# A change to a kernel

A Trainium2 kernel in raw Bass. Each change is traced through the code before it is run; then its result is given, and at the end why.

## The inputs

From the reference program:

~~~python
D_MODEL = 1024
BATCH = 1
SEQ = 128
DEPTH = 2
DEC_BATCH = 1
DEC_SEQ = 512
PAST_LEN = 128
GRID_W = 64
N_EVEN = (DEPTH + 1) // 2
N_ODD = DEPTH // 2
A_DIM = D_MODEL // 2
A_GROUPS = 4
A_GROUP_DIM = A_DIM // A_GROUPS
CHUNK = 128
B_DIM = D_MODEL // 2
B_CONV = 31
C_DIM = D_MODEL // 2
C_HEAD_DIM = 64
C_HEADS = C_DIM // C_HEAD_DIM
DECAY_LORA = 64
ICLR_LORA = 64
GATE_LORA = 128
GN_EPS = 64e-5
HEAD_DIM = 64
D_HEADS = (D_MODEL // 2) // HEAD_DIM
D_KV_HEADS = 2
D_Q_DIM = D_HEADS * HEAD_DIM
D_KV_DIM = D_KV_HEADS * HEAD_DIM
ROPE_AXIS_DIM = HEAD_DIM // 2
ROPE_THETA = 10000.0
Q_BLOCK = 128
D_FF = 2816
FFN_CONV = 3
EPS = 1e-6
kernel_name = 'hybrid_dit_gmlp_conformer_rwkv7_gqa_step'
~~~

The reference program's inputs, by name, type and shape:

~~~text
x_prompt: float32 [1, 128, 1024]
x_sample: float32 [1, 512, 1024]
cache_k: float32 [1, 1, 128, 2, 64]
cache_v: float32 [1, 1, 128, 2, 64]
state_wkv_fwd: float32 [1, 1, 8, 64, 64]
state_wkv_bwd: float32 [1, 1, 8, 64, 64]
c: float32 [1, 1024]
c_ctx: float32 [1024]
mod_w: float32 [2, 1024, 6144]
mod_b: float32 [2, 6144]
norm1_g: float32 [2, 1024]
norm2_g: float32 [2, 1024]
w_out: float32 [2, 1024, 1024]
ffn_up: float32 [2, 1024, 5632]
ffn_conv_w: float32 [2, 3, 5632]
ffn_conv_b: float32 [2, 5632]
ffn_down: float32 [2, 2816, 1024]
final_g: float32 [1024]
ab_w_in: float32 [1, 1024, 2048]
a_vnorm_g: float32 [1, 512]
a_vnorm_b: float32 [1, 512]
a_ws: float32 [1, 4, 128, 128]
a_bs: float32 [1, 4, 128]
b_conv_w: float32 [1, 31, 512]
b_conv_b: float32 [1, 512]
b_norm_g: float32 [1, 512]
cd_w_in: float32 [1, 1024, 2304]
c_mu_rkv: float32 [1, 3, 512]
c_mu_wag: float32 [1, 3, 1024]
c_w0: float32 [1, 2, 512]
c_w1: float32 [1, 2, 1024, 64]
c_w2: float32 [1, 2, 64, 512]
c_a0: float32 [1, 2, 512]
c_a1: float32 [1, 2, 1024, 64]
c_a2: float32 [1, 2, 64, 512]
c_g1: float32 [1, 1024, 128]
c_g2: float32 [1, 128, 512]
c_k_k: float32 [1, 512]
c_k_a: float32 [1, 512]
c_r_k: float32 [1, 8, 64]
c_ln_g: float32 [1, 512]
c_ln_b: float32 [1, 512]
d_q_g: float32 [1, 64]
d_k_g: float32 [1, 64]
~~~

## The kernel

This version passes the check below. Parts that the changes do not touch are left out, as marked.

~~~python
from contextlib import ExitStack
import itertools
import numpy as np
import concourse.bass as bass
from concourse import mybir
from concourse.alu_op_type import AluOpType as ALU
F32 = mybir.dt.float32
F32R = mybir.dt.float32r
ACT = mybir.ActivationFunctionType
AX = mybir.AxisListType
P = 128
D = 1024
KD = D // P
CTX, LAT = 128, 512
T = CTX + LAT
# ... lines 16 to 25 left out
KF = FF // P
EPS = 1e-6
GN_EPS = 64e-5
HD = 64
HP = 4
C = 64
NC = T // C
NCC = CTX // C
# ... lines 34 to 42 left out
PAR = {}
def _fields():
    at = 0
# ... lines 46 to 56 left out
M_O1, M_O2, M_EYE, M_LEVEL = 0, 6 * C, 12 * C, 13 * C
MASKS_0, MASKS_1 = 18 * C, 7 * C
class Steps:
# ... lines 60 to 70 left out
    def wait(self, but=0):
        if self.turn is None:
            self.eng.wait_ge(self.sem, self.n - but)
        else:
            self.eng.wait_ge(self.sem, self.turn * self.per + self.n - but)
def build(nc, io):
    ctx = ExitStack()
    with ctx:
# ... lines 79 to 88 left out
        eps_c = sb("eps_c", [P, 24])
# ... lines 90 to 92 left out
        rs = sb("rs", [P, T])
        arena_at = -(-nc.sbuf_base // 32) * 32
        arena = sb("arena", [P, ARENA])
        ps = ctx.enter_context(nc.psum_tensor("ps", [P, 8, 512], F32))
# ... lines 97 to 122 left out
        gate = sem("gate")
# ... lines 124 to 150 left out
        def product_of_parts(base, s, ks, k_all, hi, lo, halves=BY_HALF, first=0, end=None):
            wh, wl = tile_parts(base, s)
            for h, (a, b) in enumerate(halves):
                for kk in ks:
# ... lines 155 to 159 left out
                    last = nc.tensor.matmul(out, wl[:, m], hi[:, kk, t], start=False, stop=(kk == (k_all - 1 if end is None else end)))
# ... lines 161 to 188 left out
        def parts_act(act, base, n, use=None, then=None, st=None, per=0):
# ... lines 190 to 198 left out
            for s in range(2):
                if then is not None:
# ... lines 201 to 203 left out
        def parts_pool(pool, base, n, then=None, use=None):
# ... lines 205 to 209 left out
            if then is not None:
# ... lines 211 to 289 left out
        def mod_dve(dve, st, turn):
# ... lines 291 to 294 left out
            bias = par[:, PAR["mod_b"] + 48 * layer + KD * i:PAR["mod_b"] + 48 * layer + KD * (i + 1)]
            for v in range(2):
                st(nc.vector.tensor_tensor(mod[:, KD * i:KD * (i + 1), v].rearrange("p (q b) -> p q b", q=TURN), cols[:, :, :, v],
                                           bias.rearrange("p (q b) -> p q b", q=TURN), ALU.add))
# ... lines 299 to 310 left out
        def warm(act, f):
            cell = next(warm_cells)
            nc.scalar.activation(eps_c[:, cell:cell + 1], eps_c[:, 0:1], f)
        def square_act(act, o, a):
            return nc.scalar.activation(o, a, ACT.Square)
        def root_act(act, turn, n, eps):
            warm(act, ACT.Sqrt)
            act.wait_ge(sum_ready, turn + 1)
            nc.scalar.activation(rs[:, :].rearrange("p (a b) -> p a b", a=2), pair(2), ACT.Sqrt, bias=eps_c[:, eps:eps + 1],
                                 scale=1.0 / (n * P)).then_inc(root_ready, 1)
# ... lines 321 to 334 left out
        def last_parts_pool(pool, base, n, turn, then):
# ... lines 336 to 344 left out
            if then is not None:
# ... lines 346 to 357 left out
        def xa_hi_of(act, stage, k):
# ... lines 359 to 361 left out
            for a, b, v in GROUPS:
                last = nc.scalar.activation(xa_hi[:, k, 2 + a:2 + b], x[:, k, a:b], ACT.Identity, scale=amul[:, n, k, v:v + 1])
# ... lines 364 to 398 left out
        def rms_dve(dve, st, turn):
            dve.wait_ge(root_ready, turn + 1)
            st(nc.vector.reciprocal(rs[:, :], rs[:, :]))
# ... lines 402 to 406 left out
        def adaln_act(act, turn, n, hi):
            mod, amul = mods[turn], amuls[turn]
            for k in range(KD):
                if k in BY_ACT:
                    at = len(BY_ACT) * turn + BY_ACT.index(k) + 1
                    act.wait_ge(xn_ready, at)
                    for a, b, v in GROUPS:
                        last = nc.scalar.activation(h[:, k, a:b], h[:, k, a:b], ACT.Identity, scale=amul[:, n, k, v:v + 1],
                                                    bias=mod[:, 3 * KD * n + k, v:v + 1])
# ... lines 416 to 440 left out
        def source_lo(eng, who, turn, a, hi, lo, ks):
            for k in ks:
                eng.wait_ge(src_hi, turn + k + 1)
                eng.tensor_tensor(lo[:, k, :], a[:, k, :], hi[:, k, :], ALU.subtract).then_inc(src_lo[who], 1)
        def normed_dve(dve, st, k):
            ins = nc.vector.tensor_tensor(h[:, k, :], x[:, k, :], rs[:, :], ALU.mult)
# ... lines 447 to 461 left out
        def residual_of(dve, base, at, i, s):
            mod = mods[0 if base < cd["qk"] else 1]
            have(dve, base, i, s)
            for n, (a, b, v) in enumerate(CUTS):
# ... lines 466 to 532 left out
        def ab_pe(pe):
# ... lines 534 to 603 left out
            for n, js in enumerate(((34, 35), (36, 37), (38,), (39,))):
# ... lines 605 to 629 left out
        def ab_act(act, st):
# ... lines 631 to 666 left out
            nc.scalar.activation(lnmv[:, :, 1], lnmv[:, :, 1], ACT.Sqrt, bias=eps_c[:, 0:1]).then_inc(std_ready, 1)
# ... lines 668 to 679 left out
            for k in range(KA):
# ... lines 681 to 683 left out
                nc.scalar.activation(ycat[:, KA + k, :], ycat[:, KA + k, :], ACT.Silu,
                                     scale=pcol("b_norm", k)).then_inc(yb_ready, 1)
# ... lines 686 to 702 left out
        def ab_dve(dve, st):
# ... lines 704 to 791 left out
            for k in range(KA):
                for a, b, v in GROUPS:
                    last = nc.vector.tensor_tensor(ycat[:, KA + k, a:b], conv[:, k, a + PAD * v:b + PAD * v], rs[:, a:b], ALU.mult)
# ... lines 795 to 851 left out
        def ffn_act(act, st, layer):
            warm(act, ACT.Silu)
            for half in range(2):
                base, n0 = ffn[layer, half, "up"], KF * layer + KH * half
                cw, cb = PAR["conv_w"] + 6 * KF * layer + KH * half, PAR["conv_b"] + 2 * KF * layer + KH * half
                def use(i, s):
                    act.wait_ge(drained[s], i + (base + 2))
                    for a, b, v in GROUPS:
                        last = nc.scalar.activation(up[:, s, 1 + a + v:1 + b + v], up[:, s, 1 + a + v:1 + b + v], ACT.Identity,
                                                    bias=shift_of[:, s, v:v + 1])
                    st(last)
                    st.wait()
                    nc.scalar.activation(yv[:, s, :], up[:, s, 1:FFU - 1], ACT.Identity,
                                         scale=par[:, bass.ds(i + (cw + 2 * KF + s * KF), 1)],
                                         bias=par[:, bass.ds(i + (cb + s * KF), 1)]).then_inc(mid_ready, 1)
# ... lines 867 to 882 left out
        def ffn_dve(dve, st, layer):
# ... lines 884 to 886 left out
            for half in range(2):
# ... lines 888 to 894 left out
                with dve.Fori(0, KH) as i:
                    st.loop(i, 2)
                    for s in range(2):
                        have(dve, up_base, i, s)
                        nc.vector.tensor_copy(shift_of[:, s, :], ps[:, 2 * s, 0:2])
                        for a, b, v in CUTS:
                            at = 2 if a < HALF else -HALF
                            last = nc.vector.tensor_tensor(up[:, s, 1 + a + v:1 + b + v], ps[:, 2 * s + a // HALF, at + a:at + b],
                                                           rs[:, a:b], ALU.mult)
# ... lines 904 to 946 left out
        lw, la, lg = region(32000, T), region(32640, T), region(33280, T)
# ... lines 948 to 995 left out
        def cd_pe(pe):
# ... lines 997 to 1005 left out
            def query_sums(q):
                squared(2 + q)
                pe.wait_ge(hroot_ready, 1)
                for t in range(NT):
                    at = 2 * (NT * q + t)
                    last = nc.tensor.matmul(ps[:, 4, at:at + 2], hsq[q % 2][:, t * P:(t + 1) * P], head_ones[:, 0:P:HD],
# ... lines 1012 to 1070 left out
        def cd_act(act):
            base = cd["qk"]
            def shifted_key(j):
                n = QK_OF[j]
                act.wait_ge(drained[j], base + 2)
                for a, b, v in GROUPS:
                    last = nc.scalar.activation(qk[:, n, a:b], qk[:, n, a:b], ACT.Identity, bias=shift_of[:, j, v:v + 1])
# ... lines 1078 to 1080 left out
            def shifted_h(k):
                mod = mods[1]
                act.wait_ge(xn_ready, len(BY_ACT) + k + 1)
                for a, b, v in GROUPS:
                    last = nc.scalar.activation(h[:, k, a:b], h[:, k, a:b], ACT.Identity, bias=mod[:, k, v:v + 1])
# ... lines 1086 to 1088 left out
            def evict(j):
# ... lines 1090 to 1092 left out
                nc.scalar.activation(halves_of(qk[:, n, :]), pair(s), ACT.Identity, scale=pcol("qk_g", n))
                act.wait_ge(hsum_ready, j - 1)
                nc.scalar.activation(halves_of(hsq[s]), pair(s), ACT.Square).then_inc(drained[s], 1)
            def key_root(j):
                act.wait_ge(hsum_ready, j + 1)
                nc.scalar.activation(halves_of(hrs[j]), pair(2 + j), ACT.Sqrt, bias=eps_c[:, 0:1], scale=1.0 / HD).then_inc(hroot_ready, 1)
# ... lines 1099 to 1120 left out
            nc.scalar.activation(rstd, ps[:, 4, 0:HEADS * NT], ACT.Sqrt, bias=eps_c[:, 4:5]).then_inc(hroot_ready, 1)
            lora(0, lw, ACT.Tanh)
            lora(1, la, ACT.Copy)
            lora(2, lg, ACT.Sigmoid)
# ... lines 1125 to 1130 left out
            act.dma_start(io["new_k"], qk[0:HD, KA:KA + 2, 0:CTX]).then_inc(out_done, 16)
# ... lines 1132 to 1141 left out
        def cd_dve(dve, st):
# ... lines 1143 to 1167 left out
            def scaled_h(k):
                for a, b, v in GROUPS:
                    last = nc.vector.scalar_tensor_tensor(out=h[:, k, a:b], in0=x[:, k, a:b], scalar=amuls[1][:, 0, k, v:v + 1],
                                                          in1=rs[:, a:b], op0=ALU.mult, op1=ALU.mult)
                last.then_inc(xn_ready, 1)
            def scaled_key(j):
                have(dve, cd["qk"], 0, j)
                nc.vector.tensor_copy(shift_of[:, j, :], ps[:, 2 * j, 0:2])
                for a, b, v in CUTS:
                    at = 2 if a < HALF else -HALF
                    last = nc.vector.tensor_tensor(qk[:, QK_OF[j], a:b], ps[:, 2 * j + a // HALF, at + a:at + b], rs[:, a:b], ALU.mult)
# ... lines 1179 to 1189 left out
            for n, name in enumerate(("w0", "a0")):
# ... lines 1191 to 1211 left out
        def cd_pool(pool):
# ... lines 1213 to 1223 left out
            for dst, name in ((scan_w, "scan_w"), (inits, "state")):
# ... lines 1225 to 1230 left out
            pool.memset(mask01[:, 0:T:C], 0.0).then_inc(ones_ready, 1)
# ... lines 1232 to 1251 left out
        def attn_pe(pe):
# ... lines 1253 to 1273 left out
            def half(n):
                half_tile(n // 2, n % 2)
# ... lines 1276 to 1279 left out
            def score(n):
# ... lines 1281 to 1292 left out
                rows = [slice(HD * e, HD * e + HD) for e in range(2)]
# ... lines 1294 to 1310 left out
            def output(n):
                blk, t = n // NT, n % NT
                vcols = slice(HD * (blk // 2), HD * (blk // 2) + HD)
# ... lines 1314 to 1318 left out
                for b in range(len(values[0])):
                    for e in range(2):
                        last = nc.tensor.matmul(middle(n, P, 2 * P)[HD * e:HD * e + HD, :], values[e][b], probT[:, e, b, :],
# ... lines 1322 to 1345 left out
        def attn_act(act):
            base = cd["rkv"]
            def evict(j):
# ... lines 1349 to 1355 left out
                nc.scalar.activation(halves_of(rkv[:, m, :]), pair(0), ACT.Identity, scale=keep_mu[:, m:m + 1]).then_inc(drained[s], 1)
                if j + 2 < RKV_TILES:
                    tile_hi(act, base, i + 1, s)
            def expo(n):
# ... lines 1360 to 1362 left out
                for e in range(2):
                    slot, w = prob_slot(n, e), P if n % NT == 0 else T
                    nc.scalar.activation(prob[:, slot, 0:w], view(n, e), ACT.Exp, bias=srow[:, slot, 0:1],
                                         scale=rstd[:, 2 * n + e:2 * n + e + 1], accum_out=srow[:, slot, 1:2]).then_inc(e_ready, 1)
# ... lines 1367 to 1374 left out
            def key_square(m):
# ... lines 1376 to 1378 left out
                nc.scalar.activation(ksq[m % 2], rkv[:, KA + m, :], ACT.Square, scale=pcol("k_k", m)).then_inc(ksq_ready, 1)
            def key_root(m):
                act.wait_ge(ksum_ready, m + 1)
                nc.scalar.activation(halves_of(krs[m]), pair(0), ACT.Sqrt, bias=eps_c[:, 2:3]).then_inc(kroot_ready, 1)
# ... lines 1383 to 1482 left out
            st.wait()
        ones_ready = sem("ones_ready")
        def kk_norm_dve(dve, st, n):
            st(nc.vector.scalar_tensor_tensor(out=kk[:, n, :], in0=rkv[:, KA + n, :], scalar=pcol("k_k", n), in1=krs[n],
                                              op0=ALU.mult, op1=ALU.mult))
        HC = NC // 2
        RING = 4
        UNITS = [(o, d) for o in range(HP) for d in range(2)]
        LAST = len(UNITS) - 1
        END = len(UNITS)
        LATS = NC - NCC
        LEVELS = 6
        CROSSED = 4
        TRIPLES = [(0, 2), (4, 6), (2, 4), (6, 8), (8, NC)]
        LAST_TRIPLE = (2, 4)
        PAIRED = [(0, CROSSED), (CROSSED, 8), (8, NC)]
        SINGLES = [(0, HC), (HC, NC)]
        HALVES = [(0, HC), (HC, NC)]
# ... lines 1501 to 1510 stand in the diff
                out += [("GT%d" % k, "act", (0, 1))] if k < LEVELS - 1 else []
                out += [("XT%d" % k, "act", (0, 1))] if k > 1 else []
                if k == 1 and prep:
                    out += [("rate", "act", (0, 1))]
                if k == 2 and d == 0 and tail:
# ... lines 1516 to 1523 stand in the diff
            if name == "AE" or name[:2] == "XT" or (name[0] == "G" and name[1] != "T"):
                return HELD[name[0]] + g
            return None
        entry, at_position = {}, {}
        def number_entries():
# ... lines 1529 to 1537 stand in the diff
            todo += [(END, [("gate", "act", (0, 1)), ("mean", "dve", (0, 1)), ("var", "act", (0, 1))])]
            for n, names in todo:
                for name, who, banks in names:
                    for g in banks:
                        add((n, name, g), who)
        number_entries()
        emptied = {"act": sem("emptied_act"), "dve": sem("emptied_dve")}
        filled = sem("filled")
        lt_ready, x0_ready, xt0_ready, eye_ready = sem("lt_ready"), sem("x0_ready"), sem("xt0_ready"), sem("eye_ready")
        scan_ready, exp_ready = sem("scan_ready"), sem("exp_ready")
        a_ready, key_scale_ready, kd_ready, b_ready = sem("a_ready"), sem("key_scale_ready"), sem("kd_ready"), sem("b_ready")
        bonus_part, bonus_ready = sem("bonus_part"), sem("bonus_ready")
        norm_ready, scaled_y, affine_y, bonus_y = sem("norm_ready"), sem("scaled_y"), sem("affine_y"), sem("bonus_y")
        abr_ready, k_ready = sem("abr_ready"), sem("k_ready")
        step_made, step_read, y_made, y_read = sem("step_made"), sem("step_read"), sem("y_made"), sem("y_read")
        first_kr = sem("first_kr")
        first_in, sw_in, fin_out, tail_sq = sem("first_in"), sem("sw_in"), sem("fin_out"), sem("tail_sq")
        def blocks(at, count):
            return region(at, NC, count, C)
        ARIKB = [blocks(15360 + 3200 * d, 5) for d in range(2)]
        A, R, I, K, B = range(5)
        SPB, ANX = blocks(21760, 3), blocks(23680, 3)
        XT_, Y_ = blocks(25600, 1), blocks(26240, 1)
        AE, RM, QK = blocks(26880, 2), blocks(28160, 2), blocks(29440, 2)
        Vt_ = blocks(30720, 1)
        states = region(31360, LATS, C)
        gends = region(31872, 2, 16)
        scan_w = region(33920, HP, 3 * P)
        fins = region(35456, len(UNITS), C)
        inits = region(35968, len(UNITS), C)
        def scan_mask(n, w):
            at = slice(n, n + w)
            if n < MASKS_0:
                assert n + w <= MASKS_0
                return masks_0[:, at]
            return masks_1[:, n - MASKS_0:n - MASKS_0 + w]
        def spread(m, count):
            return m.unsqueeze(1).to_broadcast([m.shape[0], count, m.shape[1]])
        def flat(a):
            return a.rearrange("p c b m -> p c (b m)")
        def per_chunk(a):
            return a.rearrange("p (c t) -> p c t", t=C)
        def bank_of(key, w, chunks):
            b = held_bank(key)
            return ps[:, entry[key][3] % RING if b is None else b, 0:w * chunks].rearrange("p (c m) -> p c m", m=w)
        def triple_bank(key):
            return bank_of(key, 3 * C, 2)
        def paired_bank(key):
            a, b = PAIRED[key[2]]
            return bank_of(key, 2 * C, b - a)
        def single_bank(key):
            a, b = SINGLES[key[2]]
            return bank_of(key, C, b - a)
        def half_bank(key):
            return ps[:, entry[key][3] % RING, 0:HALF]
        def by_chunk(bank):
            return bank.rearrange("p (c m) -> p c m", m=C)
# ... lines 1595 to 1597 left out
        def half(a, g):
            return a[:, g * HALF:(g + 1) * HALF]
        def head(e):
            return slice(HD * e, HD * e + HD)
# ... lines 1602 to 1607 left out
        def factor(k):
            return ANX[:, :, 2, :] if k % 2 == 0 else Y_[:, :, 0, :]
        def turned_gram(k):
            return SPB[:, :, 0, :] if k == 0 else QK[:, :, 0, :]
        def lat_order(d):
            return list(range(NCC, NC)) if d == 0 else list(range(NC - 1, NCC - 1, -1))
        def ctx_order(d):
            return [0, 1] if d == 0 else [1, 0]
        ROUNDS = LATS - 1
        STEPS_READ = ROUNDS + 2
        def lat_state(n, q):
            return inits[:, n, :] if q == 0 else states[:, q - 1, :]
        ctx_state = states[:, LATS - 1, :]
        class Waits:
            def __init__(self, eng):
                self.eng, self.top = eng, {}
            def __call__(self, s, value):
                if value > self.top.get(s.name, 0):
                    self.eng.wait_ge(s, value)
                    self.top[s.name] = value
        def empty(wait, key):
# ... lines 1629 to 1634 stand in the diff
        def decay_and_rate_pe(wait, n, which):
            o, d = UNITS[n + 1]
            at, src = (0, lw) if which == "decay" else (P, la)
            for g in range(2):
                round_pe(wait, (n, which, g), scan_w[head(d), o, at:at + P], src[head(d)])
        def scan_pe(pe):
            wait = Waits(pe)
            def need(*keys):
                for key in keys:
                    wait(emptied[entry[key][1]], entry[key][2])
            def products(key, bank, chunks, lhs, rhs):
                empty(wait, key)
                a, b = chunks
                for c in range(a, b):
                    for e in range(2):
                        last = nc.tensor.matmul(bank[head(e), c - a, :], lhs(head(e), c), rhs(head(e), c), start=True, stop=True)
                last.then_inc(filled, 1)
            def one(a, b):
                return lambda r, c: a[r, c, b, :]
            def some(a, b0, b1):
                return lambda r, c: flat(a[:, :, b0:b1, :])[r, c, :]
# ... lines 1656 to 1658 left out
            def triples(n, name, gs, step, lhs, rhs):
                for g in gs:
                    key, (a, b) = (n, name, g), TRIPLES[g]
                    if step == 0:
                        empty(wait, key)
                    for e in range(2):
                        last = nc.tensor.matmul(triple_bank(key)[side(e, a), step, :], lhs(head(e), a + step), rhs(head(e), a + step),
# ... lines 1666 to 1668 left out
            def straight_and_crossed(n, name, k, lhs, rhs):
# ... lines 1670 to 1672 left out
                for c in range(HC):
                    for g, key in enumerate(keys):
# ... lines 1675 to 1680 left out
            def step(n, k):
# ... lines 1682 to 1689 left out
                if 1 < k < LEVELS:
                    need(*((n, "GT%d" % (k - 1), g) for g in range(2)))
                if k < LEVELS:
                    straight_and_crossed(n, "G%d", k, gt, m)
                if k < LEVELS - 1:
# ... lines 1695 to 1698 left out
                if k > 2:
                    need(*((n, "XT%d" % (k - 1), g) for g in range(2)))
                if k > 1:
                    straight_and_crossed(n, "XT%d", k, m, xt)
            def round_of(key, lhs, src):
                round_pe(wait, key, lhs, src)
# ... lines 1705 to 1709 left out
            def chain(n, r):
# ... lines 1711 to 1714 left out
                for c, s in pairs:
                    need((n, "RM", c // CROSSED))
                    last = added(N_banks, c, RM[:, c, 1, :], s, False)
                last.then_inc(step_made, 1)
            def outputs(n):
                d = UNITS[n][1]
                wait(step_read, STEPS_READ * (n + 1))
                for q, c in enumerate(lat_order(d)):
                    added(W_banks, c, lat_state(n, q), RM[:, c, 0, :], False)
                added(W_banks, ctx_order(d)[1], ctx_state, RM[:, ctx_order(d)[1], 0, :], False).then_inc(y_made, 1)
            def unit(n):
                o, d = UNITS[n]
                prep, tail, before = n < LAST, o > 0, n - 1 if n else None
                F = ARIKB[d]
                def beside(r):
                    if before is not None and r < ROUNDS:
                        chain(before, r)
                wait(abr_ready, 3 * n + 3)
                def o1(gs, step):
                    triples(n, "O1", gs, step, one(F, B), some(F, A, K))
                def o2(gs, step):
# ... lines 1736 to 1753 stand in the diff
                beside(4)
                o2((2, 3), 0)
                beside(5)
                o2((2, 3), 1)
                beside(6)
                o2((4,), 0)
                o2((4,), 1)
                if before is not None:
                    outputs(before)
                if prep:
                    decay_and_rate_pe(wait, n, "decay")
                step(n, 1)
                if prep:
                    decay_and_rate_pe(wait, n, "rate")
                step(n, 2)
                if d == 0 and tail:
                    for g in range(2):
                        round_of((n, "mean", g), head_ones, ycat1[:, o - 1, :])
# ... lines 1772 to 1776 left out
                else:
                    wait(bonus_ready, o + 1)
                    for g in range(2):
                        round_of((n, "bonus", g), head_ones, rkv[:, KA + o, :])
                step(n, 4)
                step(n, 5)
                K_R, AE_P = some(F, R, K), some(SPB, 1, 3)
                QKS, RMS = [(n, "QK", g) for g in range(3)], [(n, "RM", g) for g in range(3)]
                def of_keys(g, c, start):
                    for e in range(2):
                        last = nc.tensor.matmul(paired_bank(QKS[g])[head(e), c - PAIRED[g][0], :], F[head(e), c, K, :], K_R(head(e), c),
                                                start=start, stop=False, skip_group_check=True)
                    return last
                def of_solved(g, c):
                    for e in range(2):
                        last = nc.tensor.matmul(paired_bank(QKS[g])[head(e), c - PAIRED[g][0], :], AE[side(e, c), c, 1, :],
                                                AE_P(side(e, c), c), start=False, stop=True, skip_group_check=True)
                    if c == PAIRED[g][1] - 1:
                        last.then_inc(filled, 1)
                def of_state(g, c):
                    for e in range(2):
                        last = nc.tensor.matmul(paired_bank(RMS[g])[head(e), c - PAIRED[g][0], :], AE[side(e, c), c, 0, :],
                                                AE_P(side(e, c), c), start=True, stop=True)
                    if c == PAIRED[g][1] - 1:
                        last.then_inc(filled, 1)
                def new_values(c):
                    if c in (0, 4, 8):
                        need(QKS[c // 4])
                    added(N_banks, c, QK[:, c, 1, :], Vt_[:, c, 0, :], c % HC == 0)
                    added(W_banks, c, Vt_[:, c, 0, :], QK[:, c, 0, :], c % HC == 0)
                def keys_of(g):
                    empty(wait, QKS[g])
                    for c in range(*PAIRED[g]):
                        last = of_keys(g, c, c == PAIRED[g][0])
                    return last
                keys_of(1).then_inc(first_kr, 1)
                step(n, 6)
                keys_of(0)
                for g, chunks in enumerate(PAIRED):
                    need((n, "XT6", 0 if g == 0 else 1))
                    key = (n, "AE", g)
                    products(key, paired_bank(key), chunks, one(XT_, 0), some(ANX, 0, 2))
                keys_of(2).then_inc(first_kr, 1)
                need((n, "AE", 0), (n, "AE", 1))
                wait(first_kr, 2 * n + 1)
                for c in range(4):
                    of_solved(0, c)
                    of_solved(1, c + 4)
                empty(wait, RMS[0])
                of_state(0, 0)
                need((n, "AE", 2))
                wait(first_kr, 2 * n + 2)
                for c in (1, 2):
# ... lines 1830 to 1835 stand in the diff
                    of_state(1, c + 4)
                    new_values(c)
                empty(wait, RMS[2])
# ... lines 1839 to 1847 stand in the diff
            wait(sw_in, 32)
            wait(eye_ready, 2)
            for n in range(len(UNITS)):
                unit(n)
            need((LAST, "RM", 2))
            for r in range(ROUNDS):
                chain(LAST, r)
            for g in range(2):
                round_of((END, "gate", g), scan_w[:, HP - 1, 2 * P:3 * P], lg)
            outputs(LAST)
            wait(y_read, len(UNITS))
            for g in range(2):
                round_of((END, "mean", g), head_ones, ycat1[:, HP - 1, :])
            wait(tail_sq, HP)
            for g in range(2):
                round_of((END, "var", g), head_ones, rkv[:, HP - 1, :])
            wait(emptied["act"], entry[END, "var", 1][2])
            wait(emptied["dve"], entry[END, "mean", 1][2])
        def take_act(wait, key, out, src, f=ACT.Copy, **how):
            wait(filled, entry[key][0] + 1)
            nc.scalar.activation(out, src, f, **how).then_inc(emptied["act"], 1)
        def decay_and_rate_act(wait, n, which):
            o, d = UNITS[n + 1]
            i, dst = (0, wbuf) if which == "decay" else (1, abuf)
            for g in range(2):
                take_act(wait, (n, which, g), half(dst, g), half_bank((n, which, g)), ACT.Tanh, scale=0.5,
                         bias=bias_half[:, i, KA * d + o:KA * d + o + 1])
        def exp_of(wait, n, part):
            if n > LAST:
# ... lines 1877 to 1881 left out
            if part == 1:
                nc.scalar.activation(e2buf, gbuf, ACT.Exp, scale=-1.0).then_inc(exp_ready, 1)
            if part == 2:
                nc.scalar.activation(gbuf, gbuf, ACT.Exp).then_inc(exp_ready, 1)
        def scan_act(act):
            wait = Waits(act)
            def take_bank(key, out, src, f=ACT.Copy, **how):
                take_act(wait, key, out, src, f, **how)
            def singles(n, name, out):
                for g, (a, b) in enumerate(SINGLES):
                    take_bank((n, name, g), out[:, a:b, :], single_bank((n, name, g)))
            def turned(n, k):
                singles(n, "GT%d" % k, turned_gram(k))
            def inverse(n, k):
                singles(n, "XT%d" % k, XT_[:, :, 0, :])
            def key_scale(n):
                o = UNITS[n][0]
                wait(a_ready, n)
                nc.scalar.activation(kdbuf, abuf, ACT.Identity, bias=keep_ka[:, o:o + 1],
                                     scale=pcol("k_a", o)).then_inc(key_scale_ready, 1)
            def tail_affine(p):
                wait(scaled_y, p + 1)
                nc.scalar.activation(ycat1[:, p, :], ycat1[:, p, :], ACT.Identity, bias=pcol("ln_b", p),
                                     scale=pcol("ln_g", p)).then_inc(affine_y, 1)
# ... lines 1906 to 1919 stand in the diff
                if d == 1:
                    wait(y_made, n)
                    nc.scalar.activation(halves_of(ycat1[:, o, :]), both_W, ACT.Copy).then_inc(y_read, 1)
                if prep:
                    decay_and_rate_act(wait, n, "rate")
                turned(n, 2)
                inverse(n, 2)
                turned(n, 3)
                inverse(n, 3)
                if d == 0:
                    singles(n, "Vt", Vt_[:, :, 0, :])
                exp_of(wait, n + 1, 0)
                turned(n, 4)
                if prep:
                    key_scale(n + 1)
                inverse(n, 4)
                exp_of(wait, n + 1, 1)
                inverse(n, 5)
                exp_of(wait, n + 1, 2)
                inverse(n, 6)
                for g, (a, b) in enumerate(PAIRED):
                    key = (n, "AE", g)
                    take_bank(key, flat(AE)[:, a:b, :], paired_bank(key), scale=-1.0)
                if d == 1 and tail:
                    tail_affine(o - 1)
                if d == 0 and tail:
# ... lines 1946 to 1952 stand in the diff
                nc.scalar.activation(y1_hi[:, n, :], ycat1[:, Y1_OF[n], :], ACT.Copy).then_inc(src_hi, 1)
# ... lines 1954 to 1960 stand in the diff
        last_gate = rkv[:, 0, :]
        last_y = sem("last_y")
        class UnitStart:
            def __init__(self, dve, st, wait):
                self.dve, self.st, self.wait = dve, st, wait
            def scanned(self, n):
                dve, st, wait = self.dve, self.st, self.wait
                d = UNITS[n][1]
                wait(emptied["act"], entry[n - 1, "decay", 1][2])
                st(nc.vector.tensor_scalar(wbuf, wbuf, -0.5 * E_HALF, -0.5 * E_HALF, ALU.mult, ALU.add))
                st.wait()
                way = slice(None, None, 1 if d == 0 else -1)
                st(nc.vector.tensor_tensor_scan(gbuf[:, way], mask01[:, :], wbuf[:, way], 0.0, ALU.mult, ALU.add))
            def scanned_before(self, n):
                dve, st, wait = self.dve, self.st, self.wait
                st.wait()
                nc.vector.tensor_tensor(wbuf, gbuf, wbuf, ALU.subtract).then_inc(scan_ready, 1)
            def rates(self, n):
                dve, st, wait = self.dve, self.st, self.wait
                wait(emptied["act"], entry[n - 1, "rate", 1][2])
# ... lines 1981 to 1996 left out
            def a_b_r(self, n):
                dve, st, wait = self.dve, self.st, self.wait
                o, d = UNITS[n]
                F = ARIKB[d]
                wait(exp_ready, 3 * n + 1)
                nc.vector.tensor_tensor(F[:, :, A, :], per_chunk(kk[:, o, :]), per_chunk(wbuf), ALU.mult).then_inc(abr_ready, 1)
                wait(exp_ready, 3 * n + 2)
                wait(b_ready, n + 1)
                nc.vector.tensor_tensor(F[:, :, B, :], per_chunk(abuf), per_chunk(e2buf), ALU.mult).then_inc(abr_ready, 1)
                wait(exp_ready, 3 * n + 3)
                nc.vector.tensor_tensor(F[:, :, R, :], per_chunk(rkv[:, o, :]), per_chunk(gbuf), ALU.mult).then_inc(abr_ready, 1)
                st(nc.vector.tensor_copy(gends[:, n % 2, 0:NC], gbuf[:, (C - 1 if d == 0 else 0):T:C]))
        def scan_dve(dve, st):
            wait = Waits(dve)
            ahead = UnitStart(dve, st, wait)
            def take_bank(key, out, in1, src, op=ALU.mult):
                wait(filled, entry[key][0] + 1)
                nc.vector.tensor_tensor(out, src, in1, op).then_inc(emptied["dve"], 1)
# ... lines 2015 to 2021 stand in the diff
                    key = (n, "G%d" % k, g)
                    take_bank(key, factor(k)[:, a:b, :], spread(scan_mask(M_LEVEL + (2 * k + d) * C, C), b - a), single_bank(key))
            def chain(n, r):
                d = UNITS[n][1]
                lat, ctx_ = lat_order(d), ctx_order(d)
                def step(c, out):
                    nc.vector.tensor_scalar(out, N_banks[c // HC][:, c % HC, :], gends[:, n % 2, c:c + 1], None,
                                            ALU.mult).then_inc(step_read, 1)
                wait(step_made, ROUNDS * n + r + 1)
                step(lat[r], lat_state(n, r + 1))
                if r < NCC:
                    step(ctx_[r], ctx_state if r == 0 else fins[:, n, :])
            def y_add(n):
                o = UNITS[n][0]
                y = halves_of(ycat1[:, o, :])
                wait(y_made, n + 1)
                wait(y_read, n)
                nc.vector.tensor_tensor(y, y, both_W, ALU.add).then_inc(y_read, 1)
            def tail_bonus(n, p):
                k = rkv[:, KA + p, :]
                for g in range(2):
                    key = (n, "bonus", g)
                    take_bank(key, half(k, g), half(rkv[:, 2 * KA + p, :], g), half_bank(key))
            def tail_mean(n, p):
                y = ycat1[:, p, :]
                wait(y_read, 2 * p + 2)
                for g in range(2):
                    key = (n, "mean", g)
                    wait(filled, entry[key][0] + 1)
                    nc.vector.scalar_tensor_tensor(out=half(y, g), in0=half_bank(key), scalar=-1.0 / HD, in1=half(y, g), op0=ALU.mult,
                                                   op1=ALU.add).then_inc(emptied["dve"], 1)
            def root_part(n, part):
                wait(emptied["act"], entry[n, "var", 1][2])
                a = rs[:, part * (T // 4):(part + 1) * (T // 4)]
                return nc.vector.reciprocal(a, a)
            def tail_gate(n, p):
                wait(bonus_y, p + 1)
                for g in range(2):
                    y = half(ycat1[:, p, :], g)
                    key = (n, "gate", g)
                    take_bank(key, y, y, half_bank(key))
            def unit(n):
                o, d = UNITS[n]
                prep, tail = n < LAST, o > 0
                def beside(r):
                    if n and r < ROUNDS:
                        chain(n - 1, r)
                def root(part):
                    if d == 1 and tail:
                        ins = root_part(n, part)
                        if part == 3:
                            ins.then_inc(norm_ready, 1)
                for g in range(len(TRIPLES)):
                    triple(n, "O1", g, SPB, M_O1 + 3 * C * d)
                    if g == 0 and n:
                        st.wait()
                    beside(g)
# ... lines 2079 to 2087 stand in the diff
                if d == 0 and tail:
                    tail_mean(n, o - 1)
                factor_of(n, 3)
# ... lines 2091 to 2104 stand in the diff
                if n < KA - 1:
                    kk_norm_dve(dve, st, n + 1)
# ... lines 2107 to 2119 stand in the diff
            st.wait()
            for r in range(ROUNDS):
                chain(LAST, r)
            y_add(LAST)
            tail_mean(END, HP - 1)
            y, bonus = ycat1[:, HP - 1, :], rkv[:, KA + HP - 1, :]
            wait(emptied["act"], entry[END, "gate", 1][2])
            wait(emptied["dve"], entry[LAST, "bonus", 1][2])
            wait(emptied["dve"], entry[END, "mean", 1][2])
            st(nc.vector.scalar_tensor_tensor(out=bonus, in0=bonus, scalar=pcol("ln_b", HP - 1), in1=last_gate, op0=ALU.add, op1=ALU.mult))
            st.wait()
            st(nc.vector.scalar_tensor_tensor(out=last_gate, in0=y, scalar=pcol("ln_g", HP - 1), in1=last_gate, op0=ALU.mult, op1=ALU.mult))
            for part in range(4):
                st(root_part(END, part))
            st.wait()
            wait(tail_sq, HP)
            st(nc.vector.tensor_tensor(y, last_gate, rs[:, :], ALU.mult))
            st.wait()
            nc.vector.tensor_tensor(y, y, bonus, ALU.add).then_inc(last_y, 1)
        def scan_pool(pool, st):
# ... lines 2140 to 2145 left out
            eye = scan_mask(M_EYE, C)
# ... lines 2147 to 2149 left out
            for d in range(2):
                pool.tensor_copy(ARIKB[d][:, :, I, :], spread(eye, NC)).then_inc(eye_ready, 1)
# ... lines 2152 to 2161 left out
            def tail(p):
                y = ycat1[:, p, :]
                wait(norm_ready, p + 1)
                wait(emptied["dve"], entry[2 * (p + 1), "mean", 1][2])
                pool.tensor_tensor(y, y, rs[:, :], ALU.mult).then_inc(scaled_y, 1)
                wait(affine_y, p + 1)
                wait(emptied["dve"], entry[2 * p + 1, "bonus", 1][2])
                pool.tensor_tensor(y, y, rkv[:, KA + p, :], ALU.add).then_inc(bonus_y, 1)
            for n in range(len(UNITS)):
                o, d = UNITS[n]
                for name, got, ready in (("O1", SPB[:, :, 0, :], lt_ready), ("O2", ANX[:, :, 2, :], x0_ready)):
                    for g, (a, b) in enumerate(SINGLES):
                        wait(emptied["dve"], entry[n, name, LAST_TRIPLE[g]][2])
                        pool.tensor_tensor(got[:, a:b, :], got[:, a:b, :], spread(eye, b - a), ALU.add).then_inc(ready, 1)
                pool.wait_ge(lt_ready, 2 * n + 2)
                mask = scan_mask(M_LEVEL + (1 - d) * C, C)
                pool.tensor_tensor(XT_[:, 0:HC, 0, :], SPB[:, 0:HC, 0, :], spread(mask, HC), ALU.mult).then_inc(xt0_ready, 1)
                pool.wait_ge(xt0_ready, 3 * n + 1)
                for e in range(2):
                    pool.tensor_tensor(XT_[other(e), HC:NC, 0, :], SPB[head(e), HC:NC, 0, :], spread(mask[head(e)], NC - HC),
                                       ALU.mult).then_inc(xt0_ready, 1)
                pool.wait_ge(xt0_ready, 3 * n + 3)
                if n < LAST:
# ... lines 2185 to 2188 left out
                if d == 1 and o:
                    tail(o - 1)
# ... lines 2191 to 2198 left out
            wait(emptied["act"], entry[END, "var", 1][2])
            tile_lo(pool, cd["out"], 0, 1)
        def pass_gate(eng, n):
            eng.drain().then_inc(gate, 1)
            eng.wait_ge(gate, 4 * n)
# ... lines 2204 to 2211 left out
        def final_dve(dve, st, turn):
            rms_dve(dve, st, turn)
            for k in range(KD):
                nc.vector.scalar_tensor_tensor(out=h[:, k, :], in0=x[:, k, :], scalar=pcol("final", k), in1=rs[:, :],
# ... lines 2216 to 2330 left out
        def _(pool):
            st = Steps(pool, pool_step)
            pool.sem_inc(x_added, 2)
            for n, e in ((0, EPS), (1, GN_EPS), (2, 1e-12), (4, HD * EPS)):
                pool.memset(eps_c[:, n:n + 1], e).then_inc(eps_ready, 1)
# ... lines 2336 to 2351 left out
def constants():
# ... lines 2353 to 2355 left out
    half = np.arange(P) // HD
# ... lines 2357 to 2369 left out
def masks():
    i, j = np.arange(C)[:, None], np.arange(C)[None, :]
    one, unit = np.ones((C, C)), (i == j).astype(np.float32)
# ... lines 2373 to 2399 left out
def layout(a):
# ... lines 2401 to 2435 left out
    keys = [tile_out(np.concatenate([w[:, 2048 + HD * g:2048 + HD * (g + 1)]] * 2, 1), KD) for g in range(2)]
# ... lines 2437 to 2440 left out
    ck[0:HD, :, 0], ck[HD:P, :, 1] = ckv, ckv
# ... lines 2442 to 2447 left out
    io["scan_w"] = np.ascontiguousarray(np.stack([w2, a2, g2], 2).reshape(P, HP, 3 * P))
    io["masks_0"], io["masks_1"] = masks()
    st = np.stack([a["state_wkv_fwd"][0, 0], a["state_wkv_bwd"][0, 0]]).reshape(2, HP, 2, HD, HD)
    io["state"] = np.ascontiguousarray(st.transpose(2, 4, 1, 0, 3)).reshape(P, 2 * HP, HD)
    return io
OUTS = {"y": (P, KD, T), "new_k": (HD, 2, CTX), "new_v": (CTX, P), "new_state": (P, 2 * HP, HD)}
NCONST = 4 * P
def unpack(r):
    y = r["y"].transpose(1, 0, 2).reshape(D, T).T
    k = r["new_k"].transpose(2, 1, 0)[None, None]
    v = r["new_v"].reshape(1, 1, CTX, 2, HD)
    s = r["new_state"].reshape(2, HD, HP, 2, HD).transpose(3, 2, 0, 4, 1).reshape(2, 1, 1, HEADS, HD, HD)
    out = (y[None, :CTX], y[None, CTX:], k, v, s[0], s[1])
    return tuple(np.ascontiguousarray(o) for o in out)
~~~

## The check

Each version is built for the chip and then run in the instruction-level simulator with its race detector on. The run must end, and the outputs must be finite and agree with the reference within bounds. A version can fail by a data race, a semaphore race, a deadlock, NaN or inf, wrong values, a read of memory that it has not written, or a refusal by the build. The simulator fills memory that was never written with NaN and refuses most reads of bytes that still belong to an earlier tile.

## Change 1, to the kernel above

~~~diff
--- before.py
+++ after.py
@@ -1501,10 +1501,8 @@
         def unit_entries(n):
             o, d = UNITS[n]
             prep, tail = n < LAST, o > 0
-            out = [("O1", "dve", (0, 1))]
-            out += [("var", "act", (0, 1))] if d == 1 and tail else []
-            out += [("O1", "dve", (2, 3, 4))]
-            out += [("O2", "dve", range(5))]
+            var = [[("var", "act", (g,))] if d == 1 and tail else [] for g in range(2)]
+            out = [("O1", "both", range(4))] + var[0] + [("O1", "both", (4,))] + var[1] + [("O2", "both", range(5))]
             out += [("decay", "act", (0, 1))] if prep else []
             for k in range(1, LEVELS):
                 out += [("G%d" % k, "dve", (0, 1))]
@@ -1516,8 +1514,9 @@
                     out += [("mean", "dve", (0, 1))]
                 if k == 3:
                     out += [("Vt", "act", (0, 1)) if d == 0 else ("bonus", "dve", (0, 1))]
-            out += [("XT%d" % LEVELS, "act", (0, 1)), ("AE", "act", range(3)), ("QK", "dve", range(3)), ("RM", "dve", range(3))]
-            return out + ([("gate", "dve", (0, 1))] if d == 1 and tail else [])
+            out += [("XT%d" % LEVELS, "act", (0, 1)), ("AE", "act", range(3)), ("QK", "dve", range(3)), ("RM", "dve", (0,))]
+            gate = [("gate", "dve", (0, 1))] if d == 1 and tail else []
+            return out + gate + [("RM", "dve", (1, 2))]
         HELD = {"G": 4, "X": 6, "A": 4}
         def held_bank(key):
             name, g = key[1], key[2]
@@ -1529,9 +1528,12 @@
             emptied = {"act": 0, "dve": 0}
             spots = itertools.chain((0, 1), itertools.count(4))
             def add(key, who):
-                emptied[who] += 1
+                main = "dve" if who == "both" else who
+                emptied[main] += 1
+                if who == "both":
+                    emptied["act"] += 1
                 position = next(spots) if held_bank(key) is None else None
-                entry[key] = (len(entry), who, emptied[who], position)
+                entry[key] = (len(entry), main, emptied[main], position, emptied["act"] if who == "both" else None)
                 if position is not None:
                     at_position[position] = entry[key]
             todo = [(-1, [("decay", "act", (0, 1)), ("rate", "act", (0, 1))])] + [(n, unit_entries(n)) for n in range(len(UNITS))]
@@ -1629,6 +1631,8 @@
             last = at_position.get(entry[key][3] - RING) if entry[key][3] is not None else None
             if last:
                 wait(emptied[last[1]], last[2])
+                if last[4] is not None:
+                    wait(emptied["act"], last[4])
         def round_pe(wait, key, lhs, src):
             empty(wait, key)
             nc.tensor.matmul(half_bank(key), lhs, half(src, key[2]), start=True, stop=True).then_inc(filled, 1)
@@ -1736,18 +1740,20 @@
                     triples(n, "O2", gs, step, one(F, A), some(F, I, B + 1))
                 o1((0, 1), 0)
                 o1((0, 1), 1)
-                if d == 1 and tail:
-                    wait(tail_sq, o)
-                    for g in range(2):
+                def var(g):
+                    if d == 1 and tail:
+                        wait(tail_sq, o)
                         round_of((n, "var", g), head_ones, rkv[:, o - 1, :])
                 beside(0)
                 o1((2, 3), 0)
                 beside(1)
                 o1((2, 3), 1)
                 beside(2)
+                var(0)
                 o1((4,), 0)
                 o1((4,), 1)
                 beside(3)
+                var(1)
                 wait(k_ready, n + 1)
                 o2((0, 1), 0)
                 o2((0, 1), 1)
@@ -1830,6 +1836,9 @@
                     of_solved(2, c + 7)
                     of_state(0, c)
                 of_state(0, 3)
+                if d == 1 and tail:
+                    for g in range(2):
+                        round_of((n, "gate", g), scan_w[:, o - 1, 2 * P:3 * P], lg)
                 need((UNITS.index((o, 0)), "Vt", 1))
                 empty(wait, RMS[1])
                 for c in range(4):
@@ -1839,9 +1848,6 @@
                 for c in (4, 5):
                     of_state(2, c + 4)
                     new_values(c)
-                if d == 1 and tail:
-                    for g in range(2):
-                        round_of((n, "gate", g), scan_w[:, o - 1, 2 * P:3 * P], lg)
                 for c in range(6, NC):
                     new_values(c)
             pe.wait_ge(o_used, PAIRS - 1)
@@ -1906,14 +1912,24 @@
             def tail_square(n, p):
                 wait(emptied["dve"], entry[n, "mean", 1][2])
                 nc.scalar.activation(rkv[:, p, :], ycat1[:, p, :], ACT.Square).then_inc(tail_sq, 1)
-            def tail_root(n):
-                for g in range(2):
-                    take_bank((n, "var", g), half(rs, g), half_bank((n, "var", g)), ACT.Sqrt, bias=eps_c[:, 1:2], scale=1.0 / HD)
+            def tail_root(n, g):
+                take_bank((n, "var", g), half(rs, g), half_bank((n, "var", g)), ACT.Sqrt, bias=eps_c[:, 1:2], scale=1.0 / HD)
+            def turned_rows(n, name, g):
+                key, (a, b) = (n, name, g), TRIPLES[g]
+                out, at = (SPB[:, a:b, 2, :], 2 * C) if name == "O1" else (ANX[:, a:b, 0, :], 0)
+                take_bank(key, out, triple_bank(key)[:, :, at:at + C])
             def unit(n):
                 o, d = UNITS[n]
                 prep, tail = n < LAST, o > 0
+                for g in range(4):
+                    turned_rows(n, "O1", g)
                 if d == 1 and tail:
-                    tail_root(n)
+                    tail_root(n, 0)
+                turned_rows(n, "O1", 4)
+                if d == 1 and tail:
+                    tail_root(n, 1)
+                for g in range(5):
+                    turned_rows(n, "O2", g)
                 if prep:
                     decay_and_rate_act(wait, n, "decay")
                 turned(n, 1)
@@ -1946,7 +1962,7 @@
                     tail_square(n, o - 1)
             for n in range(len(UNITS)):
                 unit(n)
-            wait(emptied["dve"], entry[LAST, "gate", 1][2])
+            wait(emptied["dve"], entry[LAST, "RM", 2][2])
             tile_hi(act, cd["out"], 0, 0)
             tile_hi(act, cd["out"], 0, 1)
             for n in range(KD - 1):
@@ -1954,7 +1970,8 @@
             for g in range(2):
                 take_bank((END, "gate", g), half(last_gate, g), half_bank((END, "gate", g)))
             tail_square(END, HP - 1)
-            tail_root(END)
+            for g in range(2):
+                tail_root(END, g)
             act.wait_ge(last_y, 1)
             nc.scalar.activation(y1_hi[:, KD - 1, :], ycat1[:, Y1_OF[KD - 1], :], ACT.Copy).then_inc(src_hi, 1)
         Y1_OF = (4, 5, 6, 7, 0, 1, 2, 3)
@@ -2015,7 +2032,8 @@
             def triple(n, name, g, out, m):
                 key = (n, name, g)
                 a, b = TRIPLES[g]
-                take_bank(key, flat(out)[:, a:b, :], spread(scan_mask(m, 3 * C), 2), triple_bank(key))
+                at = 0 if name == "O1" else C
+                take_bank(key, flat(out)[:, a:b, at:at + 2 * C], spread(scan_mask(m + at, 2 * C), 2), triple_bank(key)[:, :, at:at + 2 * C])
             def factor_of(n, k):
                 d = UNITS[n][1]
                 for g, (a, b) in enumerate(SINGLES):
@@ -2079,9 +2097,11 @@
                 for g in range(len(TRIPLES)):
                     triple(n, "O2", g, ANX, M_O2 + 3 * C * d)
                     beside(len(TRIPLES) + g)
+                root(0)
                 factor_of(n, 1)
                 if n and d == 0:
                     y_add(n - 1)
+                root(1)
                 factor_of(n, 2)
                 if prep:
                     ahead.scanned(n + 1)
@@ -2091,14 +2111,12 @@
                 if prep:
                     ahead.scanned_before(n + 1)
                     ahead.rates(n + 1)
+                root(2)
                 if d == 1:
                     tail_bonus(n, o)
                 factor_of(n, 4)
-                root(0)
-                root(1)
+                root(3)
                 factor_of(n, 5)
-                root(2)
-                root(3)
                 if prep:
                     ahead.a_b_r(n + 1)
                     ahead.bonus_part(n + 1)
@@ -2107,13 +2125,16 @@
                 for g, (a, b) in enumerate(PAIRED):
                     key = (n, "QK", g)
                     take_bank(key, flat(QK)[:, a:b, :], spread(scan_mask(M_O1 + 3 * C * d + C, 2 * C), b - a), paired_bank(key))
-                for g, (a, b) in enumerate(PAIRED):
-                    key = (n, "RM", g)
+                def state_matrix(g):
+                    key, (a, b) = (n, "RM", g), PAIRED[g]
                     wait(eye_ready, 2)
                     wait(abr_ready, 3 * n + 3)
                     take_bank(key, flat(RM)[:, a:b, :], flat(ARIKB[d][:, :, R:K, :])[:, a:b, :], paired_bank(key), ALU.add)
+                state_matrix(0)
                 if d == 1 and tail:
                     tail_gate(n, o - 1)
+                state_matrix(1)
+                state_matrix(2)
             wait(sw_in, 32)
             for n in range(len(UNITS)):
                 unit(n)
~~~

### Trace

1. The diff, hunk by hunk.
- Hunk 1501: the O1 and O2 entries become "both". The var entries move to after O1 g3 and after O1 g4.
- Hunk 1516: the gate entries move between RM 0 and RM 1.
- Hunk 1529: a "both" entry counts on `emptied["dve"]` and on `emptied["act"]`; the act count is stored as field 4.
- Hunk 1629: `empty` also waits on `emptied["act"]` for field 4.
- Hunk 1736: the PE var rounds are split into `var(0)` and `var(1)`.
- Hunks 1830 and 1839: the PE gate rounds move to after `of_state(0, 3)`.
- Hunk 1906: `tail_root` takes g. The new `turned_rows` has ScalarE copy one C-wide third of `triple_bank(key)` into `SPB[:, a:b, 2, :]` (O1) or `ANX[:, a:b, 0, :]` (O2).
- Hunk 1946: ScalarE's final wait moves from (LAST, gate, 1) to (LAST, RM, 2).
- Hunk 1954: `tail_root(END, g)` in a loop.
- Hunk 2015: VectorE's `triple` takes only 2C columns of the bank.
- Hunks 2079 and 2091: `root(0..3)` move earlier.
- Hunk 2107: the RM takes are split around `tail_gate`.

2. Numbering of `filled`. The PE's increments must follow `len(entry)`. The new list runs O1 0-3, var 0, O1 4, var 1, O2 0-4. The PE issues `o1((0,1))`, `o1((2,3))`, `var(0)`, `o1((4,))`, `var(1)`, then the `o2` calls, which is the same order. At the unit's end the list runs QK 0-2, RM 0, gate 0-1, RM 1-2. `of_solved` increments at c = 3 (g0), c = 7 (g1) and c = 9 (g2, from `c + 7` with c = 2). `of_state(0, 3)` follows, then the two gate rounds, then `of_state(1, 7)` and `of_state(2, 9)`. The increment inside `triples` lies in lines 1666 to 1668, which are left out. The printed increments agree with the list.

3. Numbering of the `emptied` counts. ScalarE's unit issues `turned_rows` O1 0-3, `tail_root(n, 0)`, O1 4, `tail_root(n, 1)`, O2 0-4, then decay. Each call increments `emptied["act"]` once through `take_act`, and `add` counts "both" and var entries in that order. VectorE issues QK 0-2, `state_matrix(0)`, `tail_gate`, `state_matrix(1)`, `state_matrix(2)`, as listed. The last VectorE entry of LAST is now RM 2, so the changed final wait covers the gate entries before it in the count.

4. Banks and values for unit 0 (o = 0, d = 0, no tail). The four entries of n = -1 are indices 0-3 and take positions 0, 1, 4, 5, with act counts 1-4. O1 is not held, since its name starts with "O". O1 g0 is index 4, position 6, bank 6 % 4 = 2, dve count 1, act count 5. g1 to g4 take positions 7, 8, 9, 10, so banks 3, 0, 1, 2. O2 g0 to g4 take positions 11-15, banks 3, 0, 1, 2, 3. `triple_bank` is `ps[:, b, 0:384]` as [P, 2, 192]: 384 fp32 values, 1536 bytes, inside one 2 KiB bank.

5. Is a ring bank refilled before both readers finish? For O1 g4 at position 10, `empty` finds position 6 (O1 g0). It waits `emptied["dve"]` >= 1 and, through `last[4]`, `emptied["act"]` >= 5. The PE therefore stays off bank 2 until both reads are complete; the added `wait(emptied["act"], last[4])` is what holds it.

6. Are the two readers of one bank ordered against each other? For key (0, O1, 0), VectorE runs `wait(filled, entry[key][0] + 1)`, that is `filled` >= 5, then `tensor_tensor` on `triple_bank(key)[:, :, 0:128]`. ScalarE's `take_act` runs the same `wait(filled, 5)`, then `activation` on `triple_bank(key)[:, :, 128:192]`. Both operands lie in bank 2 on all 128 partitions, so all four quadrants are shared.
 - ScalarE's `turned_rows` has no wait on `emptied["dve"]`, and VectorE's `triple` has none on `emptied["act"]`.
 - Between triples VectorE waits only on `filled`, on its own steps (`st.wait()`) and, for n > 0, on `step_made`. None of these comes from ScalarE.
 - One increment of `filled` releases both instructions.
 The Trainium skill, page "PSUM — Partial Sum Buffer", states that two engines on one bank and quadrant at once raise `PSUM_COLLISION`. It includes a ScalarE read against a VectorE read, and disjoint columns of the bank, and its rule is to guard by bank, not by address. The column split does not separate these reads. This is an unordered bank conflict.

7. The same pair in later trips. For O2, `at = C`: VectorE reads columns 64-191 of each chunk and ScalarE columns 0-63, in bank 3 for (0, O2, 0), both released by `filled` >= 10. In a middle unit such as n = 3 (o = 1, d = 1) the var entries shift the positions but add no order between the two readers of an O1 bank. At n = 7 the pattern is unchanged. That gives ten unordered pairs a unit and 80 over the eight units.

8. SBUF writes by `turned_rows`. ScalarE now writes `SPB[:, a:b, 2, :]` and `ANX[:, a:b, 0, :]`. The PE reads them through `some(ANX, 0, 2)` in the AE products and `some(SPB, 1, 3)` in `of_solved` and `of_state`. The AE products follow `need((n, "XT6", ...))`, an act count later than every `turned_rows` of unit n, so that read is covered. Against unit n-1's PE reads, the write follows `filled` for an O1 matmul of unit n. The Trainium skill, page "TensorE: Matmul & The Clock Gate", states that matmuls complete in program order, so the earlier reads are done by then.

9. Values of the copied third. ScalarE copies with no mask, where VectorE multiplied by `scan_mask(m, 3 * C)`. The result is equal only if that third of the mask is all ones. The body of `masks()` is left out, so this stays open, as does the shape match's use of `side` (defined in lines 1602 to 1607, also left out). The shapes printed agree: [P, 2, 64] on both sides, fp32 from PSUM to SBUF.

10. The moved `root` calls. `root_part` waits `emptied["act"]` >= entry (n, var, 1), which ScalarE reaches after `filled` for `var(1)`. The PE issues that after `beside(3)` and `wait(tail_sq, o)`, and `tail_square` of unit n-1 supplies `tail_sq`. `root(0)` stands after all O2 takes, which already need later `filled` values, so no cycle forms. `norm_ready` still rides on part 3.

11. The moved gate rounds. `tail_gate` waits `bonus_y` >= p + 1 from Pool's `tail`, which needs `norm_ready` (step 10) and `affine_y`. ScalarE's `tail_affine` follows the AE takes, all before the gate rounds in PE order. The gate round's `empty` looks four positions back: gate 0 waits for QK 0 and gate 1 for QK 1, both taken by VectorE before `state_matrix(0)`. RM 1 waits for QK 2, so the ring drains without a deadlock.

12. Weighing. The counts agree (steps 2, 3), the refill is guarded (step 5), and no cycle was found (steps 10, 11). The fault of step 6 is certain on every schedule as a missing order: ScalarE and VectorE read PSUM bank 2 for (0, O1, 0) with only the common `filled` wait. It is met at the first triple of unit 0, ahead of any wrong value that an unmasked third (step 9, only possible) could give at the outputs. The forecast is a data race in the form of a PSUM bank conflict.

Verdict before the run: it fails with a data race (chance of passing: 14 in 100).

### Result

The version failed with a data race.

~~~text
PsumBankConflict: PSUM bank conflict (core 0): Activation READ(ps) and the earlier DVE READ(ps) both use PSUM bank 2, partitions 0-31, and nothing orders them: the earlier instruction is DVE instruction #1020 and engine Activation is only synchronized with DVE instructions through #1017.
Prior Instruction I-14380 : DVE TensorTensor wait:S[filled]>=5 out=[dt.float32@arena_set+21760:[[38528, 128], [192, 2], [1, 128]]] in=[dt.float32@ps_set+1024:[[4096, 128], [192, 2], [1, 128]], dt.float32@wslot_set+2304:[[6912, 128], [0, 2], [1, 128]]] op=AluOpType.mult  update:S[emptied_dve]++1
Current Instruction I-11356 : ACT Activation wait:S[filled]>=5 out=[dt.float32@arena_set+21888:[[38528, 128], [192, 2], [1, 64]]] in=[dt.float32@ps_set+1152:[[4096, 128], [192, 2], [1, 64]], 0, 1, 0] func=ActivationFunctionType.Copy  update:S[emptied_act]++1
~~~

## Trying a fix

Step 6 found this: bank 2 is (0, O1, 0), ACT I-11356 and DVE I-14380 share `filled` >= 5, and ACT is synchronized only through #1017, not #1020. `turned_rows` must wait for VectorE's count of its key, which cures all O1 and O2 pairs.

~~~diff
--- before.py
+++ after.py
@@ -1918,4 +1918,5 @@
                 key, (a, b) = (n, name, g), TRIPLES[g]
                 out, at = (SPB[:, a:b, 2, :], 2 * C) if name == "O1" else (ANX[:, a:b, 0, :], 0)
+                wait(emptied["dve"], entry[key][2])
                 take_bank(key, out, triple_bank(key)[:, :, at:at + C])
             def unit(n):
~~~

Each ScalarE read now follows VectorE's read of the same bank, and `empty` still holds the refill for both. VectorE's triples need no ScalarE take of the same or a later key, so no cycle appears. Its increments come in order, so the new wait is safe. The unmasked third remains a risk: `masks()` is left out, though the identity operand makes an all-ones third likely. The moved gate and root calls could also hide a fault. Passing is more likely than not. Chance of passing: 80 in 100.

The patched version passed the check.

The run confirms that one wait in `turned_rows` closes the conflict for the O1 and O2 keys; the patched version was not run on a chip. It cures the fault and adds no more order than one bank needs. It gives up the overlap of the two reads of one bank, while the split of the work stays. The forecast's likely all-ones third rests on the left-out `masks()`, and no run tested a moved hunk alone.

## Why change 1 failed

The rule comes from the Trainium skill, page "PSUM — Partial Sum Buffer": two engines may not use one bank and quadrant at once, and this holds for two reads and for disjoint columns. Before the change VectorE alone read all 3C columns, so each O1 or O2 product had one reader. A chip could be harmed too: that page states that such reads, when they overlap in time, raise `PSUM_COLLISION` and mostly return wrong data (not run on a chip).

The trace in hindsight. Step 6 decided it, with the bank number from step 4, and both hold. Step 2 rested on the left-out increment inside `triples`, and step 9 left the mask and `side` open. The patched version keeps the unmasked copy and passed, so the possible wrong values of step 9 did not arise for the check's inputs. It also keeps the numbering and the moved `root`, var and gate calls, which bears out steps 2, 3, 10 and 11 in the simulator.

To carry over. When a change splits the emptying of one PSUM bank between ScalarE and VectorE, check that the two reads are ordered wherever they share a quadrant, for example by a wait of one reader on the other's completion semaphore. A shared wait on the producer and disjoint columns do not keep two engines apart on one bank and quadrant.
